# A change to a kernel

A Trainium2 kernel in Tile for eight cores. Each change is traced through the code before it is run; then its result is given, and at the end why.

## The inputs

From the reference program:

~~~python
D_MODEL = 1024
BATCH = 1
SEQ = 1024
DEPTH = 1
PLE_DIM = 256
HG_WIDTH = 512
HG_HEADS = 4
HG_DK = HG_WIDTH // HG_HEADS
HG_CHUNK = 64
AT_WIDTH = D_MODEL - HG_WIDTH
AT_HEAD_DIM = 64
AT_Q_HEADS = AT_WIDTH // AT_HEAD_DIM
AT_KV_HEADS = 2
AT_GROUP = AT_Q_HEADS // AT_KV_HEADS
WINDOW = 128
D_FF = 2816
CONV_W = 3
EPS = 1e-6
MASK_VALUE = -1e30
LB_FLOOR = 1e-30
SPLIT_SIZES = [HG_WIDTH, HG_WIDTH, HG_WIDTH, HG_WIDTH, AT_WIDTH,
               AT_KV_HEADS * AT_HEAD_DIM, AT_KV_HEADS * AT_HEAD_DIM]
IN_WIDTH = sum(SPLIT_SIZES)
kernel_name = "hymba_style_hgrn2_swa_sink_convffn_ple"
_drawn_inputs = setup_float32
def setup_float32(seed: int = 0) -> dict:
    key = jax.random.key(0)
    ks = jax.random.split(key, 20)
    f32 = jnp.float32
    nrm = lambda k, shape, s: jax.random.normal(k, shape, f32) * s
    res_scale = (2.0 * DEPTH) ** -0.5
    return {
        "x": nrm(ks[0], (BATCH, SEQ, D_MODEL), 1.0),
        "p": nrm(ks[1], (DEPTH, BATCH, SEQ, PLE_DIM), 1.0),
        "g_mix": 1.0 + nrm(ks[2], (DEPTH, D_MODEL), 0.02),
        "w_in": nrm(ks[3], (DEPTH, D_MODEL, IN_WIDTH), D_MODEL ** -0.5),
        "lb_logits": nrm(ks[4], (DEPTH, HG_WIDTH), 0.1),
        "hg_norm_g": 1.0 + nrm(ks[5], (DEPTH, HG_WIDTH), 0.02),
        "attn_sinks": nrm(ks[6], (DEPTH, AT_Q_HEADS), 0.5),
        "w_out": nrm(ks[7], (DEPTH, D_MODEL, D_MODEL), D_MODEL ** -0.5 * res_scale),
        "g_ffn": 1.0 + nrm(ks[8], (DEPTH, D_MODEL), 0.02),
        "w_up": nrm(ks[9], (DEPTH, D_MODEL, 2 * D_FF), D_MODEL ** -0.5),
        "conv_w": nrm(ks[10], (DEPTH, CONV_W, D_FF), CONV_W ** -0.5),
        "conv_b": nrm(ks[11], (DEPTH, D_FF), 0.01),
        "w_down": nrm(ks[12], (DEPTH, D_FF, D_MODEL), D_FF ** -0.5 * res_scale),
        "g_ple": 1.0 + nrm(ks[13], (DEPTH, D_MODEL), 0.02),
        "w_ple_gate": nrm(ks[14], (DEPTH, D_MODEL, D_MODEL), D_MODEL ** -0.5),
        "w_ple_up": nrm(ks[15], (DEPTH, PLE_DIM, D_MODEL), PLE_DIM ** -0.5 * res_scale),
        "g_final": 1.0 + nrm(ks[16], (D_MODEL,), 0.02),
    }
def setup_float32(seed=0):
    import zlib
    import numpy as np
    out = dict(_drawn_inputs(seed))
    spreads = {}
    factors = {'g_mix': 8.0,
     'hg_norm_g': 28.605,
     'attn_sinks': 200.0,
     'g_ffn': 5.658,
     'conv_b': 33.57,
     'g_ple': 200.0,
     'g_final': 23.358,
     'w_ple_gate': 9.067}
    for name, (base, spread) in spreads.items():
        noise = np.random.default_rng([zlib.crc32(name.encode()), seed]).standard_normal(out[name].shape)
        drawn = base * np.exp(spread * noise) if base else spread * noise
        out[name] = __import__('jax').numpy.asarray(drawn.astype(out[name].dtype))
    for name, factor in factors.items():
        out[name] = (out[name] * factor).astype(out[name].dtype)
    return out
def setup_inputs():
    return {k: jnp.asarray(v).astype(jnp.bfloat16) for k, v in setup_float32(0).items()}
~~~

## The kernel

This version passes the check below. Parts that the changes do not touch are left out, as marked.

~~~python
from concourse import mybir
import concourse.bass as bass
from concourse.masks import make_identity
BF = mybir.dt.bfloat16
F32 = mybir.dt.float32
I32 = mybir.dt.int32
ALU = mybir.AluOpType
ACTF = mybir.ActivationFunctionType
AX = mybir.AxisListType
EPS = 1e-6
SIZES = (128, 128, 96)
WARM1 = 6
NEG = -1e30
GROUPS = [list(range(8))]
MESH = ("core_a", "core_b", "hbm")
def input_shard_spec():
    return {
        "p": (None, None, MESH, None),
        "w_down": (None, MESH, None),
        "conv_w": (None, None, MESH),
        "conv_b": (None, MESH),
    }
def kernel(tc, ins, outs):
    nc = tc.nc
    with (
        tc.sbuf_pool(name="wp", bufs=1) as wp,
        tc.sbuf_pool(name="cp", bufs=1) as cp,
        tc.sbuf_pool(name="sp", bufs=2) as sp,
        tc.psum_pool(name="ps", bufs=1) as psp,
        tc.manual_schedule(),
    ):
        body(tc, nc, ins, outs, wp, cp, sp, psp)
def body(tc, nc, ins, outs, wp, cp, sp, psp):
    V, A, P, T, SY = nc.vector, nc.scalar, nc.gpsimd, nc.tensor, nc.sync
    def bank(name, shape=(128, 512), dt=F32):
        return psp.tile(list(shape), dt, name=name, tag="b", bufs=5)
    def accbank(name, shape=(128, 512), dt=F32):
        return psp.tile(list(shape), dt, name=name, tag="acc", bufs=2)
    def big(i, name, shape=(128, 8, 512)):
        return cp.tile(list(shape), BF, name=name, tag=f"big{i}")
    def tile(name, shape, dt=F32, **kw):
        return cp.tile(list(shape), dt, name=name, **kw)
    x = ins["x"]
    w_in = ins["w_in"][0].rearrange("(k p) c -> p k c", p=128)
    wf, wq, wi, wg, waq = (big(i, n) for i, n in ((2, "wf"), (3, "wq"), (4, "wi"), (5, "wg"), (1, "waq")))
    wkv = wp.tile([128, 8, 256], BF, name="wkv", tag="w4")
    grow = tile("grow", (24, 128), BF)
    A.dma_start(out=wf[:, 0:4, :], in_=w_in[:, 0:4, 512:1024])
    for i, n in enumerate(("g_mix", "g_ffn", "g_ple")):
        A.dma_start(out=grow[i * 8:(i + 1) * 8, :], in_=ins[n][0].rearrange("(k p) -> k p", p=128))
    spid = SY.partition_id()
    xo = tile("xo", (128, 1024), BF, tag="t2e")
    xp = tile("xp", (128, 1024), BF, tag="t2d")
# ... lines 54 to 62 stand in the diff
    V.memset(wz[:], 0.0)
    dumm = tile("dumm", (128, 1))
# ... lines 65 to 71 stand in the diff
    make_identity(nc, ident[:])
    identf = tile("identf", (128, 128))
    V.tensor_copy(out=identf[:], in_=ident[:])
    si = tile("si", (128, 32), I32)
    ti = tile("ti", (128, 32), I32)
    P.iota(si[:], pattern=[[0, 32]], base=0, channel_multiplier=1)
# ... lines 78 to 83 stand in the diff
    V.tensor_single_scalar(si[:], si[:], 31, op=ALU.bitwise_and)
    V.tensor_tensor(out=xi[:], in0=si[:], in1=ti[:], op=ALU.bitwise_xor)
# ... lines 86 to 96 stand in the diff
            T.matmul(wb[:], lhsT=wz[:, 0:128], rhs=rhs, start=True, stop=True)
    junk = tile("junk", (128, 1024), BF)
    junk2 = tile("junk2", (128, 512), BF)
# ... lines 100 to 109 stand in the diff
    def transposed(src, name):
        tp = bank(name + "_tp", (128, 8, 128), BF)
# ... lines 112 to 176 stand in the diff
                T.matmul(ps[:, h, :], lhsT=w[:, k, h * 128:(h + 1) * 128], rhs=uu[:, k, 128:256],
                         start=(k == 0), stop=(k == 7))
    def projN(ps, w):
        for k in range(8):
            T.matmul(ps[:], lhsT=uu[:, k, 128:256], rhs=w[:, k, :], start=(k == 0), stop=(k == 7))
    LEV = (1, 2, 4, 8, 16, 32, 64)
    QAall = tile("QAall", (128, 8, 512), BF, tag="t8a")
    KCall = tile("KCall", (128, 8, 512), BF, tag="t8b")
# ... lines 185 to 207 stand in the diff
    q0b = tile("q0b", (128, 512), BF)
    V.tensor_tensor(out=q0b[:], in0=psq2, in1=sq[:], op=ALU.mult)
    V.tensor_tensor(out=QA[0], in0=q0b[:], in1=f[:], op=ALU.mult)
    psl = [bank("pslA", (128, 4, 4, 32)), None]
    def small_level(i, qt, kt):
        pa = psl[i // 4]
        for h in range(4):
            for b in range(4):
# ... lines 216 to 222 stand in the diff
        qo, qn, ko, kn = view(QA[i]), view(QA[i + 1]), view(KC[i]), view(KC[i + 1])
        tv = TT[m][:, 0:2 * nb].rearrange("p (n two) -> p n two", two=2)
        t0 = tv[:, :, 0].unsqueeze(2).to_broadcast([128, nb, m])
        t1 = tv[:, :, 1].unsqueeze(2).to_broadcast([128, nb, m])
        n0 = nb // 4
        V.tensor_tensor(out=qn[:, :, 1, :], in0=qo[:, :, 1, :], in1=t0, op=ALU.mult)
        V.tensor_tensor(out=kn[:, 0:n0, 0, :], in0=ko[:, 0:n0, 0, :], in1=t1[:, 0:n0], op=ALU.mult)
# ... lines 230 to 288 stand in the diff
                  in_=TT[128][:].unsqueeze(2).to_broadcast([128, 4, 2]))
    V.tensor_copy(out=sendb[:, :, 0:64], in_=pst[:].rearrange("p h (two v) -> p (h two) v", two=2))
    rec1 = tile("rec1", (128, 8, 33))
# ... lines 292 to 336 stand in the diff
    es = tile("es", (128, 8))
    rs = tile("rs", (128, 8))
    nsink = tile("nsink", (128, 8))
    V.tensor_scalar(out=nsink[:].rearrange("p (g h i) -> p g h i", g=2, h=2),
                    in0=sinkb[:].rearrange("p (g i h) -> p g h i", g=2, i=2), scalar1=-1.0, scalar2=None, op0=ALU.mult)
# ... lines 342 to 437 stand in the diff
    wpu = wp.tile([128, 2, 1024], BF, name="wpu", tag="w4")
    wpg_v = ins["w_ple_gate"][0].rearrange("(k p) c -> p k c", p=128)
    wpg = [big(4 + o, f"wpg{o}", (128, 4, 1024)) for o in range(2)]
    gfin = tile("gfin", (128, 1024), BF, tag="t2d")
    with tc.collective(replica_groups=GROUPS, shared_outs=[uab[:], ua[2], rball[:]], sems=4) as cc:
        ns = []
        def ag(o, dst, src):
            ns.append(cc.remote_dma_broadcast_einops(dst, src, remote_sem=cc.sems[o], repeat="R p f -> S p R f"))
        d0 = 0
        for o, nk in enumerate(PC):
            for d in range(d0, d0 + nk):
                for k in range(4):
                    T.matmul(hT[d], lhsT=w_out[:, k, d * 128:(d + 1) * 128], rhs=yT[:, k, :],
                             start=False, stop=(k == 3 and d == d0 + nk - 1))
            src = hTb[o][:]
            V.tensor_tensor(out=u2[o][:], in0=src,
                            in1=gT[:, 8 + d0:8 + d0 + nk].unsqueeze(2).to_broadcast([128, nk, 128]), op=ALU.mult)
            A.activation(out=sqb[:, d0:d0 + nk, :], in_=src, func=ACTF.Square, scale=1.0 / 32.0)
            ag(o, ua[o], u2[o][:].rearrange("p k t -> p (k t)"))
# ... lines 457 to 483 stand in the diff
    for j, s in enumerate(SIZES):
        cps = accbank("cps", (128, 4), BF)
        T.transpose(cps[0:s, :], crow[:, j * 128:j * 128 + s], ident[0:4, 0:4])
        V.tensor_copy(out=cT[0:s, j, :], in_=cps[0:s, :])
    pTt = tile("pTt", (128, 2, 128), BF)
    tpp = accbank("tpp", (128, 2, 128), BF)
    for k in range(2):
        T.transpose(tpp[:, k, :], pin[:, k * 128:(k + 1) * 128], ident[:])
# ... lines 492 to 497 stand in the diff
        s = SIZES[j]
        for k in ks:
            o, i = KP[k]
            T.matmul(ps[:], lhsT=w[:, k, j * 128:j * 128 + s],
                     rhs=ua[o].rearrange("p r (i t) -> p r i t", t=128)[:, 4 * rh:4 * rh + 4, i, :],
                     start=(k == 0), stop=(k == 7))
    gls = {}
    gla = tile("gla", (128, 3, 512), F32, tag="t8b")
    def conv_gate(ps, j, rh):
        s, c = SIZES[j], 512 * rh
        V.tensor_tensor(out=apad[j][:, 2 + c:2 + c + 512], in0=ps[:], in1=rbf[0:s, c:c + 512], op=ALU.mult)
        cv = sp.tile([128, 512], F32, name="cv", tag="cc_")
        V.tensor_scalar(out=cv[0:s], in0=apad[j][:, 2 + c:514 + c], scalar1=cT[0:s, j, 2:3],
                        scalar2=cT[0:s, j, 3:4], op0=ALU.mult, op1=ALU.add)
        V.scalar_tensor_tensor(out=cv[0:s], in0=apad[j][:, 1 + c:513 + c], scalar=cT[0:s, j, 1:2],
                               in1=cv[0:s], op0=ALU.mult, op1=ALU.add)
# ... lines 514 to 530 stand in the diff
        ps = bank("psu", (SIZES[j], 512))
        up_mm(ps, wub, j, 0, range(8))
        gated(ps, j, 0)
    for j in range(3):
        ps = bank("psu", (SIZES[j], 512))
        up_mm(ps, wua, j, 1, range(8))
        conv_gate(ps, j, 1)
    for nh in range(2):
        ps = accbank("pspu")
        for k in range(2):
            T.matmul(ps[:], lhsT=pTt[:, k, :], rhs=wpu[:, k, nh * 512:(nh + 1) * 512], start=(k == 0), stop=(k == 1))
        A.copy(out=pu[:, nh * 512:(nh + 1) * 512], in_=ps[:])
    for j in range(3):
        ps = bank("psu", (SIZES[j], 512))
        up_mm(ps, wub, j, 1, range(8))
        gated(ps, j, 1)
    KT = (3, 2, 2, 1)
    K0 = (0, 3, 5, 7)
    hh = tile("hh", (128, 2, 1024), F32, tag="t8a")
    h2, hg3 = hh[:, 0], hh[:, 1]
    ssq = tile("ssq", (128, 4))
    pt_, rt_ = [], []
    for lst, o, nm in ((pt_, 2, "part"), (rt_, 0, "rec")):
        b0, b1 = (big(o + i, f"{nm}{i}", (128, 4096)) for i in range(2))
        for t, lo, nk in ((b0, 0, 3), (b1, 0, 2), (b1, 2048, 2), (b0, 3072, 1)):
            lst.append(t[:, lo:lo + 1024 * nk].rearrange("p (s f) -> p s f", s=8))
    part, rec = pt_, rt_
    u3 = tile("u3", (128, 8, 128), BF, tag="t2a")
# ... lines 559 to 565 stand in the diff
        for r in range(8):
            T.matmul(ps[:], lhsT=ident[:], rhs=rec[q][:, r, :], start=(r == 0), stop=(r == 7))
        V.tensor_tensor(out=h2[:, c], in0=ps[:], in1=h1[:, c], op=ALU.add)
        A.activation(out=junk[:, c], in_=h2[:, c], func=ACTF.Square, scale=1.0 / 32.0, accum_out=ssq[:, q:q + 1])
    def rtrans(q):
        n = KT[q]
        tp = bank("u3t", (128, n, 128))
        for i in range(n):
            k = K0[q] + i
            T.transpose(tp[:, i, :], h2[:, k * 128:(k + 1) * 128], identf[:])
        V.tensor_tensor(out=u3[:, K0[q]:K0[q] + n, :], in0=tp[:],
                        in1=gT[:, 16 + K0[q]:16 + K0[q] + n].unsqueeze(2).to_broadcast([128, n, 128]), op=ALU.mult)
    def rgate(q):
        for k in range(K0[q], K0[q] + KT[q]):
            for nh in range(2):
                T.matmul(gate[nh][:], lhsT=u3[:, k, :], rhs=wpg[k // 4][:, k % 4, nh * 512:(nh + 1) * 512],
                         start=(k == 0), stop=(k == 7))
    with tc.collective(replica_groups=GROUPS, shared_outs=[*rec], sems=4) as cc:
        ns = []
        for q in range(4):
            w = 128 * KT[q]
            per = 512 // w
            for i0 in range(0, 8, per):
                ps = bank("psd", (128, per, w))
                for i in range(per):
                    rb = i0 + i
                    for j in range(3):
                        T.matmul(ps[:, i, :], lhsT=hid[j][rb // 4][:, (rb % 4) * 128:(rb % 4 + 1) * 128],
                                 rhs=wd[j][:, K0[q] * 128:K0[q] * 128 + w], start=(j == 0), stop=(j == 2))
                (A.copy if (i0 // per) % 2 else V.tensor_copy)(out=part[q][:, i0:i0 + per, :], in_=ps[:])
            ns.append(cc.remote_dma_broadcast_einops(rec[q], part[q], remote_sem=cc.sems[q],
                                                     rearrange="R p S f -> S p R f"))
        for q in range(4):
            cc.wait_inc(cc.sems[q], ns[q], acquire=[rec[q]])
# ... lines 600 to 605 left out
        l3 = bank("l3", (128, 128))
        for r in range(8):
            T.matmul(l3[:], lhsT=rec[3][:, r, :], rhs=ident[:], start=(r == 0), stop=(r == 7))
        V.scalar_tensor_tensor(out=u3[:, 7, :], in0=l3[:], scalar=gT[:, 23:24], in1=h1g[:], op0=ALU.mult, op1=ALU.add)
# ... lines 610 to 614 left out
    def rstd_sum(parts, n, name):
        r = tile(name, (128, 1))
        V.tensor_scalar(out=r[:], in0=parts[:, 0:1], scalar1=parts[:, 1:2], scalar2=EPS, op0=ALU.add, op1=ALU.add)
        for i in range(2, n):
            V.tensor_tensor(out=r[:], in0=r[:], in1=parts[:, i:i + 1], op=ALU.add)
        P.tensor_tensor(out=r[:], in0=r[:], in1=mhalf[:, 0:1], op=ALU.pow)
# ... lines 621 to 625 left out
    hv = [slice(nh * 512, (nh + 1) * 512) for nh in range(2)]
    for c, nh in zip(hv, range(2)):
        A.activation(out=gt[:, c], in_=gate[nh][:], func=ACTF.Sigmoid, scale=r2[:, 0:1])
    for c, nh in zip(hv, range(2)):
        V.tensor_tensor(out=gt[:, c], in0=gt[:, c], in1=pu[:, c], op=ALU.mult)
        V.tensor_tensor(out=h3[:, c], in0=h2[:, c], in1=gt[:, c], op=ALU.add)
        A.activation(out=junk[:, c], in_=h3[:, c], func=ACTF.Square, scale=1.0 / 32.0, accum_out=ss3[:, nh:nh + 1])
        if nh == 0:
            P.tensor_tensor(out=hg3[:, c], in0=h3[:, c], in1=gfin[:, c], op=ALU.mult)
# ... lines 635 to 638 left out
    V.tensor_tensor(out=hg3[:, hv[1]], in0=h3[:, hv[1]], in1=gfin[:, hv[1]], op=ALU.mult)
    A.activation(out=fin[0], in_=hg3[:, hv[0]], func=ACTF.Copy, scale=r3[:, 0:1])
    V.tensor_scalar(out=fin[1], in0=hg3[:, hv[1]], scalar1=r3[:, 0:1], scalar2=None, op0=ALU.mult)
    out_v = outs[0][0].rearrange("(r p) d -> p r d", p=128)
    with tc.collective(replica_groups=GROUPS, shared_outs=[fa[0][:], fa[1][:]], sems=2) as cc:
        ns = []
        for o in range(2):
            ns.append(cc.remote_dma_broadcast_einops(fa[o][:], fin[o], remote_sem=cc.sems[o], repeat="R p f -> S p R f"))
        for o in range(2):
            cc.wait_inc(cc.sems[o], ns[o], acquire=[fa[o][:]])
            SY.dma_start(out=out_v[:, :, o * 512:(o + 1) * 512], in_=fa[o][:])
~~~

## The check

Each version is built for the chip and then run in the instruction-level simulator with its race detector on. The run must end, and the outputs must be finite and agree with the reference within bounds. A version can fail by a data race, a semaphore race, a deadlock, NaN or inf, wrong values, a read of memory that it has not written, or a refusal by the build. The simulator fills memory that was never written with NaN and refuses most reads of bytes that still belong to an earlier tile. Tile gives a tile its slot at its first write; tiles of one tag take their slots in the order in which the code first writes them, while other ready work may be reordered; a deadlock over slots is found when the kernel is built.

## Change 1, to the kernel above

~~~diff
--- before.py
+++ after.py
@@ -54,9 +54,6 @@
     SY.dma_start(out=xo[:], in_=x[0, bass.ds(spid * 128, 128), :])
     SY.dma_start(out=wf[:, 4:8, :], in_=w_in[:, 4:8, 512:1024])
     SY.dma_start(out=xp[:], in_=x[0, bass.ds(((spid + 7) % 8) * 128, 128), :])
-    SY.dma_start(out=wq[:], in_=w_in[:, :, 0:512])
-    SY.dma_start(out=wkv[:], in_=w_in[:, :, 2560:2816])
-    SY.dma_start(out=wi[:], in_=w_in[:, :, 1024:1536])
     tab = tile("tab", (128, 8, 8))
     cm = tile("cm", (128, 8))
     wz = tile("wz", (128, 512), BF)
@@ -65,7 +62,7 @@
     V.memset(dumm[:], 0.0)
     ones_f = tile("ones_f", (128, 128))
     V.memset(ones_f[:], 1.0)
-    ones_b = tile("ones_b", (128, 128), BF)
+    ones_b = tile("ones_b", (128, 1), BF)
     V.memset(ones_b[:], 1.0)
     A.activation(out=dumm[:], in_=dumm[:], func=ACTF.Sigmoid)
     ident = tile("ident", (128, 128), BF)
@@ -78,6 +75,28 @@
     P.iota(ti[:], pattern=[[1, 32]], base=0, channel_multiplier=0)
     mhalf = tile("mhalf", (128, 4))
     P.memset(mhalf[:], -0.5)
+    P.memset(tab[:], 1.0)
+    P.affine_select(out=tab[:], in_=tab[:], pattern=[[1, 8], [-1, 8]], compare_op=ALU.is_ge,
+                    fill=0.0, base=-1, channel_multiplier=0)
+    SY.dma_start(out=cm[:], in_=tab[:, bass.ds(spid, 1), :].rearrange("p a b -> p (a b)"))
+    SY.dma_start(out=wq[:], in_=w_in[:, :, 0:512])
+    SY.dma_start(out=wkv[:], in_=w_in[:, :, 2560:2816])
+    SY.dma_start(out=wi[:], in_=w_in[:, :, 1024:1536])
+    sinkb = tile("sinkb", (128, 8), BF)
+    SY.dma_start(out=sinkb[:], in_=ins["attn_sinks"][0:1, :].to_broadcast([128, 8]))
+    SY.dma_start(out=waq[:], in_=w_in[:, :, 2048:2560])
+    SY.dma_start(out=wg[:], in_=w_in[:, :, 1536:2048])
+    hgn = tile("hgn", (128, 512), BF)
+    SY.dma_start(out=hgn[:], in_=ins["hg_norm_g"][0:1, :].to_broadcast([128, 512]))
+    w_out = wp.tile([128, 8, 1024], BF, name="w_out")
+    wov = ins["w_out"][0].rearrange("(k p) c -> p k c", p=128)
+    SY.dma_start(out=w_out[:, 4:6, :], in_=wov[:, 4:6, :])
+    band = tile("band", (128, 256))
+    P.memset(band[:], 0.0)
+    P.affine_select(out=band[:, 0:128], in_=band[:, 0:128], pattern=[[1, 128]], compare_op=ALU.is_ge,
+                    fill=NEG, base=-1, channel_multiplier=-1)
+    P.affine_select(out=band[:, 128:256], in_=band[:, 128:256], pattern=[[-1, 128]], compare_op=ALU.is_ge,
+                    fill=NEG, base=0, channel_multiplier=1)
     xf = tile("xf", (128, 32))
     ge = tile("ge", (128, 32))
     xi = tile("xi", (128, 32), I32)
@@ -86,11 +105,11 @@
     V.tensor_tensor(out=ge[:], in0=ti[:], in1=si[:], op=ALU.is_ge)
     V.tensor_scalar(out=xf[:], in0=xi[:], scalar1=1.0, scalar2=None, op0=ALU.add)
     V.tensor_tensor(out=xf[:], in0=xf[:], in1=ge[:], op=ALU.mult)
-    msk = {}
-    for m in (0, 1, 2, 4, 8, 16):
-        msk[m] = tile(f"msk{m}", (128, 4, 32), I32)
-        V.tensor_scalar(out=msk[m][:], in0=xf[:].unsqueeze(1).to_broadcast([128, 4, 32]), scalar1=float(m + 1),
-                        scalar2=None, op0=ALU.is_ge)
+    geq = tile("geq", (128, 7, 32), BF)
+    for i, m in enumerate((0, 1, 2, 4, 8, 16, 32)):
+        V.tensor_scalar(out=geq[:, i], in0=xf[:], scalar1=float(m + 1), scalar2=None, op0=ALU.is_ge)
+    msk = tile("msk", (128, 6, 32), BF)
+    V.tensor_tensor(out=msk[:], in0=geq[:, 0:6], in1=geq[:, 1:7], op=ALU.subtract)
     def warm(n, rhs):
         wb = psp.tile([128, 512], F32, name="wb", tag="wb", bufs=1)
         for _ in range(n):
@@ -100,10 +119,12 @@
     warm(8, wz[:])
     def sumsq(src, name):
         ss = tile(name + "_ss", (128, 2))
-        r = tile(name + "_r", (128, 1))
         A.activation(out=junk[:, 0:512], in_=src[:, 0:512], func=ACTF.Square, scale=1.0 / 32.0, accum_out=ss[:, 0:1])
         V.scalar_tensor_tensor(out=junk2[:], in0=src[:, 512:1024], scalar=1.0 / 1024.0, in1=src[:, 512:1024],
                                op0=ALU.mult, op1=ALU.mult, accum_out=ss[:, 1:2])
+        return ss
+    def rstd(ss, name):
+        r = tile(name + "_r", (128, 1))
         V.tensor_scalar(out=r[:], in0=ss[:, 0:1], scalar1=ss[:, 1:2], scalar2=EPS, op0=ALU.add, op1=ALU.add)
         P.tensor_tensor(out=r[:], in0=r[:], in1=mhalf[:, 0:1], op=ALU.pow)
         return r
@@ -112,65 +133,42 @@
         for k in range(8):
             T.transpose(tp[:, k, :], src[:, k * 128:(k + 1) * 128], ident[:])
         return tp
-    def row_scale(r, name):
+    def row_scale_pe(r, name):
         dg = sp.tile([128, 128], F32, name=name + "_dg", tag="dg")
         V.tensor_scalar(out=dg[:], in0=identf[:], scalar1=r[:, 0:1], scalar2=None, op0=ALU.mult)
         rb = accbank(name + "_rb", (128, 128))
         T.matmul(rb[:], lhsT=ones_f[:], rhs=dg[:], start=True, stop=True)
+        return rb
+    def row_scale_sb(rb, name):
         rbs = sp.tile([128, 128], F32, name=name + "_rbs", tag="rbs")
         V.tensor_copy(out=rbs[:], in_=rb[:])
         return rbs
     uu = tile("uu", (128, 8, 256), BF, tag="t4c")
-    ug = tile("ug", (128, 2, 8, 128), F32, tag="t8a")
+    ug = tile("ug", (128, 2, 8, 128), F32, tag="t8c")
     def gained(tp, s):
         for k in range(8):
             A.activation(out=ug[:, s, k, :], in_=tp[:, k, :], func=ACTF.Copy, scale=gT[:, k:k + 1])
-    def scaled(rbs, s):
-        for o in (0, 4):
-            V.tensor_tensor(out=uu[:, o:o + 4, 128 * s:128 * s + 128], in0=ug[:, s, o:o + 4, :],
-                            in1=rbs[:].unsqueeze(1).to_broadcast([128, 4, 128]), op=ALU.mult)
+    def scaled(rbs, s, o):
+        V.tensor_tensor(out=uu[:, o:o + 4, 128 * s:128 * s + 128], in0=ug[:, s, o:o + 4, :],
+                        in1=rbs[:].unsqueeze(1).to_broadcast([128, 4, 128]), op=ALU.mult)
     gT = tile("gT", (128, 24))
     gps = accbank("gps", (128, 24), BF)
     T.transpose(gps[:], grow[:], ident[0:24, 0:24])
     V.tensor_copy(out=gT[:], in_=gps[:])
-    ro_ = sumsq(xo, "xo")
+    sso_ = sumsq(xo, "xo")
+    ro_ = rstd(sso_, "xo")
     xo_tp = transposed(xo, "xo")
     gained(xo_tp, 1)
     warm(3, wz[:])
-    rbso = row_scale(ro_, "xo")
+    rbo = row_scale_pe(ro_, "xo")
+    ssp_ = sumsq(xp, "xp")
+    rbso = row_scale_sb(rbo, "xo")
     warm(2, wz[:])
-    scaled(rbso, 1)
-    rp_ = sumsq(xp, "xp")
     xp_tp = transposed(xp, "xp")
+    scaled(rbso, 1, 0)
+    scaled(rbso, 1, 4)
+    rp_ = rstd(ssp_, "xp")
     gained(xp_tp, 0)
-    P.memset(tab[:], 1.0)
-    P.affine_select(out=tab[:], in_=tab[:], pattern=[[1, 8], [-1, 8]], compare_op=ALU.is_ge,
-                    fill=0.0, base=-1, channel_multiplier=0)
-    SY.dma_start(out=cm[:], in_=tab[:, bass.ds(spid, 1), :].rearrange("p a b -> p (a b)"))
-    sinkb = tile("sinkb", (128, 8), BF)
-    SY.dma_start(out=sinkb[:], in_=ins["attn_sinks"][0:1, :].to_broadcast([128, 8]))
-    SY.dma_start(out=waq[:], in_=w_in[:, :, 2048:2560])
-    hgn = tile("hgn", (128, 512), BF)
-    SY.dma_start(out=wg[:], in_=w_in[:, :, 1536:2048])
-    SY.dma_start(out=hgn[:], in_=ins["hg_norm_g"][0:1, :].to_broadcast([128, 512]))
-    band = tile("band", (128, 256))
-    P.memset(band[:], 0.0)
-    P.affine_select(out=band[:, 0:128], in_=band[:, 0:128], pattern=[[1, 128]], compare_op=ALU.is_ge,
-                    fill=NEG, base=-1, channel_multiplier=-1)
-    P.affine_select(out=band[:, 128:256], in_=band[:, 128:256], pattern=[[-1, 128]], compare_op=ALU.is_ge,
-                    fill=NEG, base=0, channel_multiplier=1)
-    attT = tile("attT", (128, 4, 128), BF)
-    P.memset(attT[:], 0.0)
-    att32 = tile("att32", (128, 4, 32), BF)
-    P.memset(att32[:], 0.0)
-    apad = [tile(f"apad{j}", (s, 1026), BF) for j, s in enumerate(SIZES)]
-    for j, s in enumerate(SIZES):
-        P.memset(apad[j][:, 0:2], 0.0)
-    sc = tile("sc", (128, 8, 64), F32, tag="t2c")
-    P.memset(sc[:, 0, :], 0.0)
-    wkd = tile("wkd", (128, 8, 2, 128), BF, tag="wkd")
-    for o in (0, 64):
-        P.tensor_copy(out=wkd[:, :, :, o:o + 64], in_=wkv[:, :, 0:128].rearrange("p k (g d) -> p k g d", g=2))
     def projT(ps, w, hs):
         for h in hs:
             for k in range(8):
@@ -185,23 +183,28 @@
     QA = [QAall[:, i] for i in range(8)]
     KC = [KCall[:, i] for i in range(8)]
     psf = bank("psf", (128, 4, 128))
-    projT(psf, wf, range(1))
-    rbsp = row_scale(rp_, "xp")
-    projT(psf, wf, range(1, 4))
-    scaled(rbsp, 0)
+    projT(psf, wf, range(4))
+    rbp = row_scale_pe(rp_, "xp")
+    psq = bank("psq", (128, 4, 128))
+    projT(psq, wq, range(4))
     f = tile("f", (128, 512), F32, tag="t2a")
     psf2 = psf[:].rearrange("p h t -> p (h t)")
     A.activation(out=f[:], in_=psf2, func=ACTF.Sigmoid)
     A.activation(out=KC[0], in_=psf2, func=ACTF.Sigmoid, scale=-1.0)
+    wkd = tile("wkd", (128, 8, 2, 128), BF, tag="wkd")
+    for o in (0, 64):
+        P.tensor_copy(out=wkd[:, :, :, o:o + 64], in_=wkv[:, :, 0:128].rearrange("p k (g d) -> p k g d", g=2))
     V.tensor_scalar(out=f[:], in0=f[:], scalar1=1e-30, scalar2=None, op0=ALU.add)
     TT = {1: f}
-    for m in LEV:
+    def decay(m):
         nb = 512 // (2 * m)
         tv = TT[m][:, 0:2 * nb].rearrange("p (n two) -> p n two", two=2)
         TT[2 * m] = tile(f"TN{m}", (128, nb))
         V.tensor_tensor(out=TT[2 * m][:], in0=tv[:, :, 0], in1=tv[:, :, 1], op=ALU.mult)
-    psq = bank("psq", (128, 4, 128))
-    projT(psq, wq, range(4))
+    rbsp = row_scale_sb(rbp, "xp")
+    for m in (1, 2):
+        decay(m)
+    scaled(rbsp, 0, 0)
     psq2 = psq[:].rearrange("p h t -> p (h t)")
     sq = sp.tile([128, 512], F32, name="sq", tag="sg_")
     A.activation(out=sq[:], in_=psq2, func=ACTF.Sigmoid)
@@ -216,7 +219,7 @@
                 c0 = h * 128 + b * 32
                 T.matmul(pa[32 * b:32 * b + 32, i % 4, h, :], lhsT=kt[:, c0:c0 + 32], rhs=qt[:, c0:c0 + 32],
                          start=True, stop=True, tile_position=(0, 32 * b))
-    def level(i):
+    def level(i, tasks=()):
         m = LEV[i]
         nb = 512 // (2 * m)
         view = lambda t: t.rearrange("p (n two m) -> p n two m", two=2, m=m)
@@ -230,59 +233,61 @@
         P.tensor_tensor(out=kn[:, n0:nb, 0, :], in0=ko[:, n0:nb, 0, :], in1=t1[:, n0:nb], op=ALU.mult)
         A.activation(out=kn[:, :, 1, :], in_=ko[:, :, 1, :], func=ACTF.Copy)
         A.activation(out=qn[:, :, 0, :], in_=qo[:, :, 0, :], func=ACTF.Copy)
+    level(0)
+    decay(4)
+    scaled(rbsp, 0, 4)
     psk = bank("psk", (128, 2, 256))
     for g in range(2):
         for k in range(8):
             T.matmul(psk[:, g, :], lhsT=wkd[:, k, g, :], rhs=uu[:, k, :], start=(k == 0), stop=(k == 7))
-    kT = tile("kT", (128, 2, 256), BF)
-    A.activation(out=kT[:], in_=psk[:], func=ACTF.Copy)
+    level(1)
+    decay(8)
     small_level(0, q0b[:], KC[0])
-    level(0)
     small_level(1, QA[0], KC[0])
-    level(1)
+    level(2)
+    decay(16)
     psv = accbank("psv", (128, 2, 128))
     for s in range(2):
         for k in range(8):
             T.matmul(psv[:, s, :], lhsT=uu[:, k, 128 * s:128 * s + 128], rhs=wkv[:, k, 128:256],
                      start=(k == 0), stop=(k == 7))
     small_level(2, QA[1], KC[1])
-    level(2)
     small_level(3, QA[2], KC[2])
     level(3)
-    psl[1] = bank("pslB", (128, 4, 4, 32))
+    decay(32)
     psi = bank("psi")
     projN(psi, wi)
+    level(4)
+    decay(64)
+    level(5)
+    vN = tile("vN", (128, 512), BF)
+    A.activation(out=vN[:], in_=psi[:], func=ACTF.Copy)
+    level(6)
+    kT = tile("kT", (128, 2, 256), BF)
+    A.activation(out=kT[:], in_=psk[:], func=ACTF.Copy)
+    psl[1] = bank("pslB", (128, 4, 4, 32))
     small_level(4, QA[3], KC[3])
-    level(4)
+    psa = bank("psa", (128, 4, 128))
+    projT(psa, waq, range(4))
     small_level(5, QA[4], KC[4])
-    level(5)
+    tk = bank("tk", (128, 4, 128), BF)
+    for h in range(4):
+        T.transpose(tk[:, h, :], KC[7][:, h * 128:(h + 1) * 128], ident[:])
+    kN = tile("kN", (128, 4, 128), BF)
+    V.tensor_copy(out=kN[:], in_=tk[:])
     pa = psl[1]
     for h in range(4):
         for b in (0, 64):
             c0 = h * 128 + b
             T.matmul(pa[b:b + 32, 2, h, :], lhsT=KC[5][:, c0:c0 + 32], rhs=QA[5][:, c0 + 32:c0 + 64],
                      start=True, stop=True, tile_position=(0, b))
-    level(6)
-    vN = tile("vN", (128, 512), BF)
-    A.activation(out=vN[:], in_=psi[:], func=ACTF.Copy)
-    fb = tile("fb", (128, 1))
-    bandb = tile("bandb", (128, 2, 256), BF)
-    V.tensor_scalar(out=fb[:], in0=cm[:, 0:1], scalar1=-1.0, scalar2=-NEG, op0=ALU.add, op1=ALU.mult)
-    for i in range(2):
-        V.tensor_scalar(out=bandb[:, i, 0:128], in0=band[:, 0:128], scalar1=fb[:, 0:1], scalar2=None, op0=ALU.add)
-        V.tensor_copy(out=bandb[:, i, 128:256], in_=band[:, 128:256])
-    tk = bank("tk", (128, 4, 128), BF)
+    pst = bank("pst", (128, 4, 128))
     for h in range(4):
-        T.transpose(tk[:, h, :], KC[7][:, h * 128:(h + 1) * 128], ident[:])
-    kN = tile("kN", (128, 4, 128), BF)
-    V.tensor_copy(out=kN[:], in_=tk[:])
+        T.matmul(pst[:, h, :], lhsT=kN[:, h, :], rhs=vN[:, h * 128:(h + 1) * 128], start=True, stop=True)
     pa64 = accbank("pa64", (64, 4, 64))
     for h in range(4):
         c0 = h * 128
         T.matmul(pa64[:, h, :], lhsT=KC[6][:, c0:c0 + 64], rhs=QA[6][:, c0 + 64:c0 + 128], start=True, stop=True)
-    pst = bank("pst", (128, 4, 128))
-    for h in range(4):
-        T.matmul(pst[:, h, :], lhsT=kN[:, h, :], rhs=vN[:, h * 128:(h + 1) * 128], start=True, stop=True)
     send = tile("send", (128, 8, 33))
     sendb = send[:].bitcast(BF)
     V.tensor_copy(out=send[:, :, 32].rearrange("p (h two) -> p h two", two=2),
@@ -292,45 +297,19 @@
     rec1b = rec1[:].bitcast(BF)
     send2 = tile("send2", (128, 8, 64), BF)
     rec2 = tile("rec2", (128, 8, 64), BF)
-    w_out = wp.tile([128, 8, 1024], BF, name="w_out")
-    wov = ins["w_out"][0].rearrange("(k p) c -> p k c", p=128)
+    sc = tile("sc", (128, 8, 64), F32, tag="t2c")
+    P.memset(sc[:, 0, :], 0.0)
     crow = tile("crow", (4, 352), BF)
     pin = tile("pin", (128, 256), BF)
     wua = wp.tile([128, 8, 352], BF, name="wua")
     wub = wp.tile([128, 8, 352], BF, name="wub")
     w_up = ins["w_up"][0].rearrange("(k p) c -> p k c", p=128)
-    with tc.collective(replica_groups=GROUPS, shared_outs=[rec1[:], rec2[:]], sems=2) as cc:
-        n = cc.remote_dma_broadcast_einops(rec1[:], send[:], remote_sem=cc.sems[0], rearrange="R p S f -> S p R f")
-        P.memset(w_out[:, 4, 0:2], 0.0)
-        SY.dma_start(out=w_out[:, 4:7, :], in_=wov[:, 4:7, :])
-        psa = bank("psa", (128, 4, 128))
-        projT(psa, waq, range(4))
-        aqT = tile("aqT", (128, 4, 128), BF)
-        A.activation(out=aqT[:], in_=psa[:], func=ACTF.Copy, scale=0.125)
-        for i, m in enumerate((0, 1, 2, 4, 8, 16)):
-            V.copy_predicated(att32[:], msk[m][:], psl[i // 4][:, i % 4])
-        cc.wait_inc(cc.sems[0], n, acquire=[rec1[:]])
-        V.tensor_copy(out=sc[:, 1, :], in_=rec1b[:, 0, 0:64])
-        for j in range(1, 7):
-            V.scalar_tensor_tensor(out=sc[:, j + 1, :], in0=sc[:, j, :], scalar=rec1[:, j, 32:33],
-                                   in1=rec1b[:, j, 0:64], op0=ALU.mult, op1=ALU.add)
-        V.tensor_copy(out=send2[:], in_=sc[:])
-        n = cc.remote_dma_broadcast_einops(rec2[:], send2[:], remote_sem=cc.sems[1], rearrange="R p S f -> S p R f")
-        P.memset(w_out[:, 7, 0:2], 0.0)
-        SY.dma_start(out=w_out[:, 7:8, :], in_=wov[:, 7:8, :])
-        SY.dma_start(out=w_out[:, 0:4, :], in_=wov[:, 0:4, :])
-        SY.dma_start(out=crow[0:3, :], in_=ins["conv_w"][0])
-        SY.dma_start(out=crow[3:4, :], in_=ins["conv_b"][0:1, :])
-        SY.dma_start(out=pin[:], in_=ins["p"][0, 0])
-        SY.dma_start(out=wua[:], in_=w_up[:, :, bass.ds(spid * 352, 352)])
-        for b in (0, 64):
-            V.tensor_copy(out=attT[b:b + 32, :, b + 32:b + 64], in_=pa[b:b + 32, 2])
-        V.tensor_copy(out=attT[0:64, :, 64:128], in_=pa64[:])
-        for b in range(4):
-            V.tensor_copy(out=attT[32 * b:32 * b + 32, :, 32 * b:32 * b + 32], in_=att32[32 * b:32 * b + 32])
-        av = tile("av", (128, 2, 128), BF)
-        V.tensor_copy(out=av[:], in_=psv[:])
-        cc.wait_inc(cc.sems[1], n, acquire=[rec2[:]])
+    fb = tile("fb", (128, 1))
+    bandb = tile("bandb", (128, 2, 256), BF)
+    V.tensor_scalar(out=fb[:], in0=cm[:, 0:1], scalar1=-1.0, scalar2=-NEG, op0=ALU.add, op1=ALU.mult)
+    for i in range(2):
+        V.tensor_scalar(out=bandb[:, i, 0:128], in0=band[:, 0:128], scalar1=fb[:, 0:1], scalar2=None, op0=ALU.add)
+        V.tensor_copy(out=bandb[:, i, 128:256], in_=band[:, 128:256])
     mx = tile("mx", (128, 8))
     nmx = tile("nmx", (128, 8))
     sume = tile("sume", (128, 8))
@@ -342,96 +321,144 @@
     yT = tile("yT", (128, 8, 128), BF)
     pr_sb = tile("pr_sb", (128, 8, 256), BF, tag="t4a")
     pT = tile("pT", (128, 8, 2, 128), BF, tag="t4b")
-    scs = []
-    for g in range(2):
-        for hh in range(2):
-            s_ = bank(f"sc{g}{hh}", (128, 2, 256))
-            T.matmul(s_[:], lhsT=ident[:], rhs=bandb[:], start=True, stop=False)
-            for i in range(2):
-                T.matmul(s_[:, i, :], lhsT=aqT[64 * hh:64 * hh + 64, 2 * g + i, :],
-                         rhs=kT[64 * hh:64 * hh + 64, g, :], start=False, stop=(i == 1))
-            b2 = slice(4 * g + 2 * hh, 4 * g + 2 * hh + 2)
-            V.tensor_reduce(out=mx[:, b2], in_=s_[:], axis=AX.X, op=ALU.max)
-            V.scalar_tensor_tensor(out=nmx[:, b2], in0=mx[:, b2], scalar=-1.0, in1=nsink[:, b2],
-                                   op0=ALU.mult, op1=ALU.min)
-            for i in range(2):
-                h, sl = 4 * g + 2 * i + hh, 4 * g + 2 * hh + i
-                A.activation(out=pr_sb[:, h, :], in_=s_[:, i, :], func=ACTF.Exp,
-                             bias=nmx[:, sl:sl + 1], accum_out=sume[:, sl:sl + 1])
-            scs.append(s_)
+    aqT = tile("aqT", (128, 4, 128), BF)
+    av = tile("av", (128, 2, 128), BF)
+    attT = tile("attT", (128, 4, 128), BF)
+    sA = tile("sA", (128, 6, 4, 32), BF)
+    scs = {}
+    def scores(g, hh):
+        s_ = bank(f"sc{g}{hh}", (128, 2, 256))
+        T.matmul(s_[:], lhsT=ident[:], rhs=bandb[:], start=True, stop=False)
+        for i in range(2):
+            T.matmul(s_[:, i, :], lhsT=aqT[64 * hh:64 * hh + 64, 2 * g + i, :],
+                     rhs=kT[64 * hh:64 * hh + 64, g, :], start=False, stop=(i == 1))
+        scs[g, hh] = s_
+    def softmax(g, hh):
+        b2 = slice(4 * g + 2 * hh, 4 * g + 2 * hh + 2)
+        V.tensor_reduce(out=mx[:, b2], in_=scs[g, hh][:], axis=AX.X, op=ALU.max)
+        V.scalar_tensor_tensor(out=nmx[:, b2], in0=mx[:, b2], scalar=-1.0, in1=nsink[:, b2],
+                               op0=ALU.mult, op1=ALU.min)
+        for i in range(2):
+            h, sl = 4 * g + 2 * i + hh, 4 * g + 2 * hh + i
+            A.activation(out=pr_sb[:, h, :], in_=scs[g, hh][:, i, :], func=ACTF.Exp,
+                         bias=nmx[:, sl:sl + 1], accum_out=sume[:, sl:sl + 1])
+    def normalized(g):
         g4 = slice(4 * g, 4 * g + 4)
         V.tensor_tensor(out=es[:, g4], in0=nmx[:, g4], in1=nsink[:, g4], op=ALU.subtract)
         A.activation(out=es[:, g4], in_=es[:, g4], func=ACTF.Exp)
-    psg = bank("psg")
-    projN(psg, wg)
-    po = accbank("po", (128, 4, 128))
-    for h in range(4):
-        T.matmul(po[:, h, :], lhsT=attT[:, h, :], rhs=vN[:, h * 128:(h + 1) * 128], start=True, stop=False)
-        T.matmul(po[:, h, :], lhsT=QA[7][:, h * 128:(h + 1) * 128], rhs=rec2[:, 2 * h:2 * h + 2, :],
-                 start=False, stop=True)
-    A.activation(out=dumm[:], in_=es[:, 0:1], func=ACTF.Sigmoid)
-    sg = sp.tile([128, 512], F32, name="sg", tag="sg_")
-    A.activation(out=sg[:], in_=psg[:], func=ACTF.Sigmoid)
-    gg = tile("gg", (128, 512), F32, tag="t2b")
-    P.tensor_tensor(out=gg[:], in0=sg[:], in1=hgn[:], op=ALU.mult)
-    pvb = accbank("pvb", (128, 4, 128))
-    for g in range(2):
-        g4 = slice(4 * g, 4 * g + 4)
         V.tensor_tensor(out=sume[:, g4], in0=sume[:, g4], in1=es[:, g4], op=ALU.add)
         V.reciprocal(out=rs[:, g4].rearrange("p (i h) -> p i h", i=2),
                      in_=sume[:, g4].rearrange("p (h i) -> p i h", h=2))
         for h in range(4 * g, 4 * g + 4):
             V.tensor_scalar(out=pr_sb[:, h, :], in0=pr_sb[:, h, :], scalar1=rs[:, h:h + 1], scalar2=None, op0=ALU.mult)
+    def probsT(g):
         tps = bank("tps", (128, 4, 2, 128), BF)
         for hh in range(4):
             for s in range(2):
                 T.transpose(tps[:, hh, s, :], pr_sb[:, g * 4 + hh, s * 128:(s + 1) * 128], ident[:])
         V.tensor_copy(out=pT[:, 4 * g:4 * g + 2], in_=tps[:, 0:2])
         A.copy(out=pT[:, 4 * g + 2:4 * g + 4], in_=tps[:, 2:4])
+    def values(g):
         for hh in range(4):
             h = 4 * g + hh
             o = 64 * (h % 2)
             for s in range(2):
                 T.matmul(pvb[o:o + 64, h // 2, :], lhsT=av[:, s, 64 * g:64 * g + 64], rhs=pT[:, h, s, :],
                          start=(s == 0), stop=(s == 1), tile_position=(0, o))
+    with tc.collective(replica_groups=GROUPS, shared_outs=[rec1[:], rec2[:]], sems=2) as cc:
+        n = cc.remote_dma_broadcast_einops(rec1[:], send[:], remote_sem=cc.sems[0], rearrange="R p S f -> S p R f")
+        P.memset(w_out[:, 6, 0:2], 0.0)
+        SY.dma_start(out=w_out[:, 6:8, :], in_=wov[:, 6:8, :])
+        P.memset(w_out[:, 0, 0:2], 0.0)
+        SY.dma_start(out=w_out[:, 0:2, :], in_=wov[:, 0:2, :])
+        A.activation(out=aqT[:], in_=psa[:], func=ACTF.Copy, scale=0.125)
+        A.copy(out=sA[:, 0:4], in_=psl[0][:])
+        A.copy(out=sA[:, 4:6], in_=psl[1][:, 0:2])
+        V.tensor_copy(out=av[:], in_=psv[:])
+        P.memset(attT[:], 0.0)
+        P.tensor_tensor(out=sA[:], in0=sA[:], in1=msk[:].unsqueeze(2).to_broadcast([128, 6, 4, 32]), op=ALU.mult)
+        P.tensor_tensor(out=sA[:, 0:3], in0=sA[:, 0:3], in1=sA[:, 3:6], op=ALU.add)
+        P.tensor_tensor(out=sA[:, 0], in0=sA[:, 0], in1=sA[:, 1], op=ALU.add)
+        for b in range(4):
+            b32 = slice(32 * b, 32 * b + 32)
+            P.tensor_tensor(out=attT[b32, :, b32], in0=sA[b32, 0], in1=sA[b32, 2], op=ALU.add)
+        for g in range(2):
+            for hh in range(2):
+                scores(g, hh)
+        psg = bank("psg")
+        projN(psg, wg)
+        softmax(0, 0)
+        softmax(0, 1)
+        cc.wait_inc(cc.sems[0], n, acquire=[rec1[:]])
+        V.tensor_copy(out=sc[:, 1, :], in_=rec1b[:, 0, 0:64])
+        for j in range(1, 7):
+            V.scalar_tensor_tensor(out=sc[:, j + 1, :], in0=sc[:, j, :], scalar=rec1[:, j, 32:33],
+                                   in1=rec1b[:, j, 0:64], op0=ALU.mult, op1=ALU.add)
+        V.tensor_copy(out=send2[:], in_=sc[:])
+        n = cc.remote_dma_broadcast_einops(rec2[:], send2[:], remote_sem=cc.sems[1], rearrange="R p S f -> S p R f")
+        P.memset(w_out[:, 2, 0:2], 0.0)
+        SY.dma_start(out=w_out[:, 2:4, :], in_=wov[:, 2:4, :])
+        SY.dma_start(out=crow[0:3, :], in_=ins["conv_w"][0])
+        SY.dma_start(out=crow[3:4, :], in_=ins["conv_b"][0:1, :])
+        SY.dma_start(out=pin[:], in_=ins["p"][0, 0])
+        SY.dma_start(out=wua[:], in_=w_up[:, :, bass.ds(spid * 352, 352)])
+        cc.wait_inc(cc.sems[1], n, acquire=[rec2[:]])
+    th = sp.tile([128, 512], F32, name="th", tag="sg_")
+    softmax(1, 0)
+    A.activation(out=th[:], in_=psg[:], func=ACTF.Tanh, scale=0.5)
+    softmax(1, 1)
+    normalized(0)
+    gg = tile("gg", (128, 512), F32, tag="t2b")
+    V.scalar_tensor_tensor(out=gg[:], in0=th[:], scalar=1.0, in1=hgn[:], op0=ALU.add, op1=ALU.mult)
+    for b in (0, 64):
+        V.tensor_copy(out=attT[b:b + 32, :, b + 32:b + 64], in_=pa[b:b + 32, 2])
+    V.tensor_copy(out=attT[0:64, :, 64:128], in_=pa64[:])
+    po = accbank("po", (128, 4, 128))
+    for h in range(4):
+        T.matmul(po[:, h, :], lhsT=attT[:, h, :], rhs=vN[:, h * 128:(h + 1) * 128], start=True, stop=False)
+        T.matmul(po[:, h, :], lhsT=QA[7][:, h * 128:(h + 1) * 128], rhs=rec2[:, 2 * h:2 * h + 2, :],
+                 start=False, stop=True)
     t1_ = tile("t1_", (128, 512), BF)
     y = tile("y", (128, 512), BF)
     sso = tile("sso", (128, 4))
     ro = tile("ro", (128, 4))
-    for h in (0, 1):
+    for h in range(4):
         A.activation(out=junk[:, 0:128], in_=po[:, h, :], func=ACTF.Square, scale=128 ** -0.5, accum_out=sso[:, h:h + 1])
-    V.tensor_tensor(out=t1_[:], in0=po[:].rearrange("p h v -> p (h v)"), in1=gg[:], op=ALU.mult)
-    for h in (2, 3):
-        A.activation(out=junk[:, 0:128], in_=po[:, h, :], func=ACTF.Square, scale=128 ** -0.5, accum_out=sso[:, h:h + 1])
+    pvb = accbank("pvb", (128, 4, 128))
+    probsT(0)
+    V.scalar_tensor_tensor(out=t1_[:], in0=po[:].rearrange("p h v -> p (h v)"), scalar=0.5, in1=gg[:],
+                           op0=ALU.mult, op1=ALU.mult)
     V.tensor_scalar(out=ro[:], in0=sso[:], scalar1=EPS, scalar2=None, op0=ALU.add)
     P.tensor_tensor(out=ro[:], in0=ro[:], in1=mhalf[:, 0:4], op=ALU.pow)
-    A.copy(out=yT[:, 4:8, :], in_=pvb[:])
+    normalized(1)
+    values(0)
+    probsT(1)
     for h in range(4):
         V.tensor_scalar(out=y[:, h * 128:(h + 1) * 128], in0=t1_[:, h * 128:(h + 1) * 128], scalar1=ro[:, h:h + 1],
                         scalar2=None, op0=ALU.mult)
+    values(1)
     PC = (2, 2, 4)
     hTb = [bank(f"hT{i}", (128, nk, 128)) for i, nk in enumerate(PC)]
+    hT = [b_[:, i, :] for b_, nk in zip(hTb, PC) for i in range(nk)]
     for b_, nk in zip(hTb, PC):
         T.matmul(b_[:], lhsT=wz[:, 0:128], rhs=wz[:, 0:128 * nk], start=True, stop=False)
-    hT = [b_[:, i, :] for b_, nk in zip(hTb, PC) for i in range(nk)]
     for d in range(8):
-        for k in (8, 4, 5, 6, 7):
-            c = slice(d * 128, (d + 1) * 128)
-            if k == 8:
-                T.matmul(hT[d], lhsT=xo[:, c], rhs=ident[:], start=False, stop=False)
-            else:
-                T.matmul(hT[d], lhsT=w_out[:, k, c], rhs=yT[:, k, :], start=False, stop=False)
+        T.matmul(hT[d], lhsT=xo[:, d * 128:(d + 1) * 128], rhs=ident[:], start=False, stop=False)
+    A.copy(out=yT[:, 4:8, :], in_=pvb[:])
     ty = bank("ty", (128, 4, 128), BF)
     for k in range(4):
         T.transpose(ty[:, k, :], y[:, k * 128:(k + 1) * 128], ident[:])
-    V.tensor_copy(out=yT[:, 0:2, :], in_=ty[:, 0:2])
-    A.copy(out=yT[:, 2:4, :], in_=ty[:, 2:4])
+    V.tensor_copy(out=yT[:, 0:4, :], in_=ty[:])
+    for d in range(8):
+        for k in (4, 5, 6, 7):
+            T.matmul(hT[d], lhsT=w_out[:, k, d * 128:(d + 1) * 128], rhs=yT[:, k, :], start=False, stop=False)
+    A.activation(out=dumm[:], in_=dumm[:], func=ACTF.Silu)
     KP = [(0, 0), (0, 1), (1, 0), (1, 1), (2, 0), (2, 1), (2, 2), (2, 3)]
     u2 = [tile(f"u2_{o}", (128, nk, 128), BF) for o, nk in enumerate(PC)]
     uab = big(0, "uab", (128, 2, 8, 256))
     ua = [uab[:, 0], uab[:, 1], big(1, "ua2")[:]]
-    h1Ts = tile("h1Ts", (128, 8, 128))
-    h1 = tile("h1", (128, 1024))
+    h1t = tile("h1t", (128, 2, 1024), F32, tag="t8c")
+    h1Ts, h1 = h1t[:, 0].rearrange("p (k t) -> p k t", k=8), h1t[:, 1]
     sqb = tile("sqb", (128, 8, 128), BF, tag="t2c")
     rball = tile("rball", (128, 8, 128), F32, tag="t4c")
     wd = [wp.tile([s, 1024], BF, name=f"wd{j}") for j, s in enumerate(SIZES)]
@@ -457,27 +484,24 @@
             d0 += nk
         P.memset(wub[:, 0, 0:2], 0.0)
         SY.dma_start(out=wub[:], in_=w_up[:, :, bass.ds(spid * 352 + 2816, 352)])
+        msb = accbank("msb", (128, 1))
+        for k in range(8):
+            T.matmul(msb[:], lhsT=sqb[:, k, :], rhs=ones_b[:], start=(k == 0), stop=(k == 7))
+        r1 = tile("r1", (128, 1))
+        V.tensor_scalar(out=r1[:], in0=msb[:], scalar1=EPS, scalar2=None, op0=ALU.add)
+        P.tensor_tensor(out=r1[:], in0=r1[:], in1=mhalf[:, 0:1], op=ALU.pow)
+        warm(2, wz[:])
+        rb1 = row_scale_sb(row_scale_pe(r1, "r1"), "r1")
+        ag(3, rball[:], rb1[:])
+        P.memset(wd[0][:, 0:2], 0.0)
         for j, s in enumerate(SIZES):
             SY.dma_start(out=wd[j][:], in_=ins["w_down"][0, j * 128:j * 128 + s, :])
         SY.dma_start(out=wpu[:], in_=ins["w_ple_up"][0].rearrange("(k p) c -> p k c", p=128))
         for o in range(2):
             SY.dma_start(out=wpg[o][:], in_=wpg_v[:, 4 * o:4 * o + 4, :])
         SY.dma_start(out=gfin[:], in_=ins["g_final"][:].unsqueeze(0).to_broadcast([128, 1024]))
-        msb = accbank("msb", (128, 1))
-        for k in range(8):
-            T.matmul(msb[:], lhsT=sqb[:, k, :], rhs=ones_b[:, 0:1], start=(k == 0), stop=(k == 7))
-        r1 = tile("r1", (128, 1))
-        V.tensor_scalar(out=r1[:], in0=msb[:], scalar1=EPS, scalar2=None, op0=ALU.add)
-        P.tensor_tensor(out=r1[:], in0=r1[:], in1=mhalf[:, 0:1], op=ALU.pow)
-        rb1 = row_scale(r1, "r1")
-        ag(3, rball[:], rb1[:])
         for i, (lo, nk) in enumerate(((0, 2), (2, 2), (4, 4))):
             A.copy(out=h1Ts[:, lo:lo + nk, :], in_=hTb[i][:])
-        for i in range(2):
-            hN = bank("hN")
-            for d in range(4):
-                T.transpose(hN[:, d * 128:(d + 1) * 128], h1Ts[:, 4 * i + d, :], identf[:])
-            A.copy(out=h1[:, 512 * i:512 * i + 512], in_=hN[:])
         for o, dst in enumerate((*ua, rball[:])):
             cc.wait_inc(cc.sems[o], ns[o], acquire=[dst])
     cT = tile("cT", (128, 3, 4))
@@ -492,6 +516,9 @@
     V.tensor_copy(out=pTt[:], in_=tpp[:])
     warm(WARM1, wz[:])
     pu = tile("pu", (128, 1024), BF, tag="t2b")
+    apad = [tile(f"apad{j}", (s, 1026), BF) for j, s in enumerate(SIZES)]
+    for j, s in enumerate(SIZES):
+        P.memset(apad[j][:, 0:2], 0.0)
     hid = [[tile(f"hid{j}_{rh}", (s, 512), BF) for rh in range(2)] for j, s in enumerate(SIZES)]
     rbf = rball[:].rearrange("p r t -> p (r t)")
     def up_mm(ps, w, j, rh, ks):
@@ -514,17 +541,26 @@
         V.scalar_tensor_tensor(out=cv[0:s], in0=apad[j][:, c:512 + c], scalar=cT[0:s, j, 0:1],
                                in1=cv[0:s], op0=ALU.mult, op1=ALU.add)
         sg_ = sp.tile([128, 512], F32, name="sg_", tag="sg_")
-        A.activation(out=sg_[0:s], in_=cv[0:s], func=ACTF.Sigmoid)
+        A.activation(out=sg_[0:s], in_=cv[0:s], func=ACTF.Silu)
         gl = gla[0:s, j, :]
-        P.tensor_tensor(out=gl, in0=cv[0:s], in1=rbf[0:s, c:c + 512], op=ALU.mult)
-        P.tensor_tensor(out=gl, in0=gl, in1=sg_[0:s], op=ALU.mult)
+        P.tensor_tensor(out=gl, in0=sg_[0:s], in1=rbf[0:s, c:c + 512], op=ALU.mult)
         gls[j] = gl
     def gated(ps, j, rh):
         V.tensor_tensor(out=hid[j][rh][:], in0=gls[j], in1=ps[:], op=ALU.mult)
     pss = [bank("psu", (SIZES[j], 512)) for j in range(3)]
-    for ks in ((0, 1), (2, 3), (4, 5, 6, 7)):
+    for ks in ((0, 1), (2, 3)):
         for j in range(3):
             up_mm(pss[j], wua, j, 0, ks)
+    hN = accbank("hN")
+    for d in range(4):
+        T.transpose(hN[:, d * 128:(d + 1) * 128], h1Ts[:, d, :], identf[:])
+    A.copy(out=h1[:, 0:512], in_=hN[:])
+    for j in range(3):
+        up_mm(pss[j], wua, j, 0, (4, 5, 6, 7))
+    hN = accbank("hN")
+    for d in range(4):
+        T.transpose(hN[:, d * 128:(d + 1) * 128], h1Ts[:, 4 + d, :], identf[:])
+    A.copy(out=h1[:, 512:1024], in_=hN[:])
     for j in range(3):
         conv_gate(pss[j], j, 0)
     for j in range(3):
@@ -559,7 +595,7 @@
     h1g = tile("h1g", (128, 128))
     V.tensor_scalar(out=h1g[:], in0=h1Ts[:, 7, :], scalar1=gT[:, 23:24], scalar2=None, op0=ALU.mult)
     gate = [accbank(f"gate{nh}") for nh in range(2)]
-    psr = {}
+    A.activation(out=dumm[:], in_=dumm[:], func=ACTF.Sigmoid)
     def rsum(q):
         c = slice(K0[q] * 128, (K0[q] + KT[q]) * 128)
         ps = bank("psr", (128, 128 * KT[q]))
~~~

### Trace

1. Hunks in order.
   - Loads of `wq`, `wkv`, `wi` move below the `cm` load. `ones_b` shrinks to (128,1). `tab`, `sinkb`, `waq`, `wg`, `hgn`, `w_out[:,4:6]` and `band` move up.
   - Masks become `geq` (128,7,32) and `msk` (128,6,32), bf16.
   - `sumsq`, `row_scale` and `scaled` are split; `ug` goes to tag `t8c`; `wkd` moves.
   - `decay(m)` is interleaved with `level(i)`; `kT`, `tk`, `psa`, `pst` are reordered.
   - The first collective gains `sA`, `attT`, the four `scores`, `psg` and two softmaxes. Sigmoid gating becomes Tanh.
   - `hT` accumulation is reordered; `h1Ts`/`h1` become `h1t` in `t8c`; `wd[0]` gains a memset. Silu replaces Sigmoid times input; `hN` moves to tag `acc`; `apad` memsets move.

2. Loads. Are all `w_out` planes still filled? `4:6` is loaded early, `6:8` and `0:2` after the first broadcast, `2:4` after the second: 0 to 7, each once. The memsets at planes 6, 0 and 2 precede their DMA in the code and overlap its bytes, so Tile orders them. `cm` reads `tab` after its memset and select. `sinkb` and `hgn` are written before `nsink` and `gg`. The remaining printed use of `ones_b` is `rhs=ones_b[:]`, one column.

3. Masks. `xf` is (xor+1) where t>=s, else 0. Thresholds are 1, 2, 3, 5, 9, 17, 33. For xor=0, xf=1: only `geq[0]` is 1, so `msk[0]`=1. For xor=5 and t>s, xf=6: `geq[0..3]` are 1, so `msk[3]`=1 alone. For xor=31, xf=32: `geq[5]`=1, `geq[6]`=0, so `msk[5]`=1. The masks are disjoint and select the level that the old successive overwrites left. Differences are exactly 0 or 1.

4. Masked sum. `sA[:, 0:4]` comes from `psl[0]` (four levels), `sA[:, 4:6]` from `psl[1][:, 0:2]`. Is every PSUM byte read here written? `small_level` runs h=0..3 and b=0..3 over 32-row strips for each of levels 0 to 5, so yes. Plane 2 of `psl[1]` is partial, but only rows 0:32 and 64:96 are read, which are written.
   Can a discarded entry be infinite, so that times zero gives NaN? The factors are q, k from Sigmoid and products of decays near or below 1; finite.
   The reduction adds planes 3 to 5 onto 0 to 2, then 1 onto 0, then 2. GpSimd touches only SBUF here. The Trainium skill's GPSIMD page warns that consecutive Pool instructions are no barrier across cores, but each of these reads the partitions it writes, and Tile tracks the dependencies besides.

5. `attT`. The memset precedes four diagonal blocks; vector copies then fill `[b:b+32, :, b+32:b+64]` and `[0:64, :, 64:128]`. The blocks are disjoint and all come before `po`.

6. Decay order. `level(i)` needs `TT[LEV[i]]`. Before level 0: decay(1), made by m=1, and m=2 give `TT[2]`, `TT[4]`. Step correction: the printed loop is `for m in (1, 2)`, giving exactly these. Then decay(4) gives 8, decay(8) gives 16 before level 2, decay(16) gives 32, decay(32) gives 64 before level 4, decay(64) gives 128 before level 5. Level 6 reads `TT[64]`, and the send reads `TT[128]`. Every name is written before its read.

7. `uu`. `scaled(rbso,1,0)` and `(1,4)` fill columns 128:256 before `psf`. `scaled(rbsp,0,0)` and `(0,4)` fill 0:128 before `psk` and `psv`. The `rbp` accbank is read by `row_scale_sb` before `psv` takes a slot.

8. Tag `b`, five slots, by first write: `xo_tp`, `xp_tp`, `psf`, `psq`, `psk`, then `pslA`, `psi`, `pslB`, `psa`, `tk`, `pst`. At `pst` the live ones are `pslA`, `pslB` and `psa`; `psi` went with `vN` and `psk` with `kT`. At the scores `pslA` leaves with the `sA` copy, `psa` with `aqT`, `tk` with `kN`, `pst` with `sendb`. `pslB` stays for `pa[b:b+32, 2]`, so `pslB` plus four scores makes five.

9. Does `psg`, the sixth, deadlock? Its first write precedes `softmax(0, 0)` in the code. It needs `sc00` released, by one reduce on Vector and two Exp on Scalar. These depend on the scores matmuls, `nsink` and `nmx`; none depends on `psg`, and on Vector and Scalar nothing ahead of them does. Only the tensor queue holds at `psg`; the other queues' ready work proceeds, and the slot frees. No cycle.

10. Later slots. `softmax(0, 1)`, `softmax(1,*)`, `th` and the copies of `pa[b:b+32, 2]` release the rest before `probsT`. Three `hT`, `ty` and one `tps` fit five. `h1Ts` copies release `hT` before `pss`. Tag `acc`: `psv` goes with `av`, `pa64` with `attT`, before `po` and `pvb`; `msb`, `r1_rb`, `cps`, `tpp` and both `hN` have readers placed before the next need.

11. Space. `t8c` adds 8 KiB and `h1Ts` plus `h1` remove 8 KiB. `sA` adds 1,536 bytes; masks fall from 3,072 to 832 with `geq`. Growth is small or negative. `ug` readers end before `h1t` is written; `uu` and `waq` readers precede the `rball` and `ua2` use.

12. Arithmetic. Sigmoid(x) equals 0.5(1+tanh(x/2)): `gg` holds (th+1) times `hgn` and `t1_` multiplies by 0.5, with one PSUM input. `Silu(cv)` equals cv times Sigmoid(cv); the skill's ScalarE page lists both functions. `dumm` was memset first.

13. `hT`. The zeroing matmul starts each bank before xo, then planes 4 to 7, then 0 to 3, with no second start. `yT[:,4:8]` is copied from `pvb` after `values(1)`. `apad` columns 0:2 are set before `conv_gate`; `wd[0]`'s memset precedes its DMA.

14. Weighing: the riskiest new access is the first write of `psg`, closed by `softmax(0, 0)`, which frees `sc00` without needing `psg`. No fault was found in the printed lines; the forecast is that the check is met.

Verdict before the run: it passes the check (chance of passing: 75 in 100).

### Result

The version passed the check.

## Why change 1 passed

A near version deadlocked:

~~~text
concourse.bass_interp.DeadlockException: Deadlock detected!
Tile QAall_268 (needed by I-358, InstTensorTensor from kernel.py::213) is waiting for a slot of tag 't8a' of pool 'cp' (bufs=1); all of that tag's slots are held by ug_202.
If the tiles on a line above must be live at the same time, raise bufs= for their tag or give some of them another tag.
Core 0, ins I-360, InstTensorTensor from kernel.py::231 deadlocked waiting for instruction I-358, InstTensorTensor from kernel.py::213 to complete in instruction I-360
Core 0, ins I-361, InstTensorTensor from kernel.py::232 deadlocked waiting for instruction I-360, InstTensorTensor from kernel.py::231 to start in instruction I-361
[cut]
~~~

From that version to this one:

~~~diff
--- before.py
+++ after.py
@@ -145,5 +145,5 @@
         return rbs
     uu = tile("uu", (128, 8, 256), BF, tag="t4c")
-    ug = tile("ug", (128, 2, 8, 128), F32, tag="t8a")
+    ug = tile("ug", (128, 2, 8, 128), F32, tag="t8c")
     def gained(tp, s):
         for k in range(8):
@@ -458,6 +458,6 @@
     uab = big(0, "uab", (128, 2, 8, 256))
     ua = [uab[:, 0], uab[:, 1], big(1, "ua2")[:]]
-    h1Ts = tile("h1Ts", (128, 8, 128))
-    h1 = tile("h1", (128, 1024))
+    h1t = tile("h1t", (128, 2, 1024), F32, tag="t8c")
+    h1Ts, h1 = h1t[:, 0].rearrange("p (k t) -> p k t", k=8), h1t[:, 1]
     sqb = tile("sqb", (128, 8, 128), BF, tag="t2c")
     rball = tile("rball", (128, 8, 128), F32, tag="t4c")
~~~

The easiest place to break is slot order on a one-slot tag. The change starts the levels before `uu` is finished: `QA[0]` is written and `level(0)` runs, and only then comes `scaled(rbsp, 0, 4)`, the last reader of `ug`. `QAall` has `tag="t8a"`.

In the near version `ug` sat on that tag as well. The message says so: `QAall_268`, needed by I-358, waits for `t8a` (bufs=1), held by `ug_202`. Counted from the hunk headers, line 213 is `V.tensor_tensor(out=QA[0], ...)`, so I-358 is the Vector write of `QA[0]`. `ug` can be released only after `scaled(rbsp, 0, 4)`, which the code issues on Vector behind that write, under `tc.manual_schedule()`. Neither can go first. The rule comes from the message and the code: a tile's first write waits until the slot's holder has had its last reader.

Here `ug` has `tag="t8c"`, so `QAall` finds its slot free. The next tile on `t8c`, `h1t`, is first written long after `scaled(rbsp, 0, 4)`, so it waits on nothing behind itself. It also pays for the space: 8,192 bytes added, 4,096 each for `h1Ts` and `h1` removed.

In the kernel before the change both tiles shared `t8a` safely, because `scaled(rbsp, 0)` covered both halves before `QA[0]` was written.

The trace in hindsight. The forecast was right. Step 11 came nearest: it placed `ug` before `h1t` on `t8c`, but no step asked what the old tag `t8a` would do once `level(0)` precedes `scaled(rbsp, 0, 4)`, so the real danger was not tested.

Step 4 gives a false protection in "each of these reads the partitions it writes". Pool cores count from the operand's start, so for `b32` starting at 32 core 0 serves partitions 32 to 47, which core 2 wrote in the full-height add before. A wait or an explicit drain closes that; the step's other half, Tile's tracking, is what it rests on. Not run on a chip.

The counts 1,536, 3,072 and 832 recount correctly. The pass settles the `psg` slot doubt of step 9 and the tag `acc` order of step 10.

To carry over. When work is interleaved so that a tile's first write moves ahead of the last read of an earlier tile, check whether both share a tag with one slot and whether that last read sits behind the write on its engine.
